# Transformer block with two gated FFNs around retention and latent attention

A Trainium2 kernel in raw Bass, and a series of changes to it. Each change is traced through the code, then its result is given.

The sync queue streams weights in units through three `raw` slots; the scalar engine copies each unit into `w_hi`, the vector engine subtracts to get `w_lo`, and the tensor engine forms each weight product from three matmuls in `mm3`. Units are numbered across the first FFN, the mixing stage and the second FFN, and the counts `raw_full`, `hi_ready`, `lo_ready` and `unit_used` pass a slot from engine to engine. Matmul results stand in eight PSUM banks; the vector engine adds the down-projection results into `acc_t` and counts each group on `acc_ready`. The norms sum squares through `ssq`, reduce them over partitions with matmuls against `ones`, and spread the factor back through a bank. The residual held in `hT` is copied to the DRAM tensor `spill` before the pair loops and copied back once `mix_ready` reaches `4 * PAIRS`.

## The inputs

The reference program's inputs, by name, type and shape:

~~~text
x: float32 [1, 256, 2048]
meta_tokens: float32 [16, 2048]
ffn1_pre_norm: float32 [1, 2048]
ffn1_w_gate: float32 [1, 2048, 5632]
ffn1_w_up: float32 [1, 2048, 5632]
ffn1_w_down: float32 [1, 5632, 2048]
ffn1_post_norm: float32 [1, 2048]
mix_pre_norm: float32 [1, 2048]
w_in: float32 [1, 2048, 4928]
ret_group_norm: float32 [1, 1024]
mla_q_norm: float32 [1, 512]
mla_w_uq: float32 [1, 512, 1536]
mla_kv_norm: float32 [1, 256]
mla_w_uk: float32 [1, 256, 1024]
mla_w_uv: float32 [1, 256, 1024]
w_out: float32 [1, 2048, 2048]
mix_post_norm: float32 [1, 2048]
ffn2_pre_norm: float32 [1, 2048]
ffn2_w_gate: float32 [1, 2048, 5632]
ffn2_w_up: float32 [1, 2048, 5632]
ffn2_w_down: float32 [1, 5632, 2048]
ffn2_post_norm: float32 [1, 2048]
~~~

## The kernel

This version passes the check below. Parts that the changes do not touch are left out, as marked.

~~~python
from contextlib import ExitStack
import numpy as np
import concourse.bass as bass
from concourse import mybir
ACT = mybir.ActivationFunctionType
ALU = mybir.AluOpType
AX = mybir.AxisListType
F32 = mybir.dt.float32
F32R = mybir.dt.float32r
P = 128
DM, FF = 2048, 5632
REAL, META = 256, 16
TOK = REAL + META
KC = DM // P
HEADS, DH, ROPE = 8, 128, 64
Q_RANK, KV_RANK = 512, 256
QC, CC = Q_RANK // P, KV_RANK // P
EPS = 1e-6
MLA_SCALE = float(DH + ROPE) ** -0.5
PAIRS = HEADS // 2
UNIT = 2048
SLOTS = 3
SEG = 512
SEGS = FF // SEG
FFN_UNITS = 12 * SEGS
PRE_UNITS = 7
PAIR_UNITS = 11
OUT_UNITS = 4
U_FFN = (0, FFN_UNITS + PRE_UNITS + PAIRS * (PAIR_UNITS + OUT_UNITS))
U_PRE = FFN_UNITS
U_MIX = U_PRE + PRE_UNITS
U_ALL = U_FFN[1] + FFN_UNITS
C_RQ, C_RK, C_RV, C_RG = 0, 1024, 2048, 3072
C_CQ, C_CKV, C_KR = 4096, 4608, 4864
A_FFN = (0, 4 + 4 * SEGS + 4 + 4 * PAIRS)
A_MIX = 4 + 4 * SEGS
A_DONE = tuple(a + 4 + 4 * (n - 1) for a, n in ((A_FFN[0], SEGS), (A_MIX, PAIRS), (A_FFN[1], SEGS)))
POOL_OUT = (14, 38, 62)
TILES = (0, 18, 21)
X_AHEAD = 6
UNIT_AT_CHUNK = (3, 8, 13)
G_PRE, G_POST = (0, 2 * KC, 4 * KC), (KC, 3 * KC, 5 * KC)
G_RET = 6 * KC
G_Q, G_KV = G_RET + HEADS, G_RET + HEADS + QC
GAINS = G_KV + CC
# ... lines 46 to 74 left out
def build(nc, a, out):
    ctx = ExitStack()
    with ctx:
        def sb(name, shape, dt=F32):
            return ctx.enter_context(nc.sbuf_tensor(name, shape, dt))
        def sem(name):
            return ctx.enter_context(nc.semaphore(name))
# ... lines 82 to 124 left out
        MIX = TOK + 3 * REAL + 2 * 640 + 2 * 3 * P + 2 * REAL + 2 * TOK + QC * REAL
# ... lines 126 to 142 left out
        bank = [ctx.enter_context(nc.psum_tensor(f"bank{i}", [P, 512], F32)) for i in range(8)]
        spill = nc.dram_tensor("h_spill", (P, KC * TOK), F32).ap()
# ... lines 145 to 227 left out
        def split_parts(u0, kind):
            if kind == "kr":
                src = slot(raw, u0, k=KC, n=KC * ROPE)
                hi, lo = (slot(r, u0, k=KC).rearrange("p k (r n) -> p k r n", r=2) for r in (w_hi, w_lo))
                return [(src, hi[:, :, r, :], lo[:, :, r, :]) for r in range(2)]
            if kind == "uq":
                src = slot(raw, u0, k=QC, n=QC * 384).rearrange("p k (h n) -> p k h n", h=2)
                hi, lo = (slot(r, u0, k=QC, n=QC * 384) for r in (w_hi, w_lo))
                cut = [(slice(0, DH), slice(0, 2 * DH)), (slice(DH, DH + ROPE), slice(2 * DH, 384))]
                return [(src[:, :, :, a_], *(x[:, :, b_].rearrange("p k (h n) -> p k h n", h=2) for x in (hi, lo)))
                        for a_, b_ in cut]
            n = CC * 256 if kind == "ukv" else UNIT
            return [tuple(x[:, u0 % SLOTS, 0:n] for x in (raw, w_hi, w_lo))]
        def pair_kind(j):
            return {8: "uq", 9: "ukv", 10: "ukv"}.get(j, "full")
        kt = {name: a[name].rearrange("(k p) n -> p k n", p=P) for name in
              ("ffn1_w_gate", "ffn1_w_up", "ffn1_w_down", "ffn2_w_gate", "ffn2_w_up",
               "ffn2_w_down", "w_in", "mla_w_uq", "mla_w_uk", "mla_w_uv", "w_out")}
        FILL = 32
        def by_dve(c):
            return c % 3 == 2
        block = ctx.enter_context(nc.Block())
        @block.sync
        def _(sp):
            def load(u, u0, halves):
                if not (isinstance(u, int) and u < SLOTS):
                    sp.wait_ge(lo_ready, u - SLOTS + 1)
                for d, s in halves:
                    sp.dma_start(d, s).then_inc(raw_full[u0 % SLOTS], 16)
            def gate_up(u, u0, w, col, kh):
                v = slot(raw, u0, k=8)
                load(u, u0, [(v[:, 4 * i:4 * i + 4, :],
                              kt[w][:, 8 * kh + 4 * i:8 * kh + 4 * i + 4, bass.ds(col, 256)])
                             for i in range(2)])
            def down(u, u0, w, k0, k1, q):
                v = slot(raw, u0, k=4)
                load(u, u0, [(v[:, 2 * i:2 * i + 2, :], kt[w][:, bass.ds(k, 2), q * 512:q * 512 + 512])
                             for i, k in enumerate((k0, k1))])
            def ffn_loads(f, between=None):
                g, up, dn = (f"ffn{f + 1}_w_{x}" for x in ("gate", "up", "down"))
                U = U_FFN[f]
                def half(u, u0, col, between=None):
                    for j, (w, kh) in enumerate(((g, 0), (g, 1), (up, 0), (up, 1))):
                        gate_up(u + j, u0 + j, w, col, kh)
                        if between is not None and j < 3:
                            between(j)
                half(U, U, 0, between)
                half(U + 4, U + 4, 256)
                with sp.Fori(0, SEGS - 1) as i:
                    u0 = U + 8
                    u = sp.snap(i * 12 + u0)
                    col0 = sp.snap(i * SEG + SEG)
                    col1 = sp.snap(i * SEG + SEG + 256)
                    k0 = sp.snap(i * 4)
                    k1 = sp.snap(i * 4 + 2)
                    half(u, u0, col0)
                    for q in range(4):
                        down(u + 4 + q, u0 + 4 + q, dn, k0, k1, q)
                    half(u + 8, u0 + 8, col1)
                for q in range(4):
                    u = U + FFN_UNITS - 4 + q
                    down(u, u, dn, 4 * SEGS - 4, 4 * SEGS - 2, q)
# ... lines 290 to 333 left out
            sp.wait_ge(h_ready, 2 * KC)
            sp.dma_start(spill, hT[:, :]).then_inc(spilled, 16)
            def decay_load(src_p):
                sp.dma_start(decay, a["decay"][src_p]).then_inc(decay_in, 16)
                sp.dma_start(decay_meta[0:META], a["decay_meta"][src_p]).then_inc(decay_in, 16)
            cols = {c: c for c in (0, C_RK, C_RV, C_RG)}
            pair_loads(U_MIX, U_MIX, cols, 0, 0)
            sp.wait_ge(lat_normed, 2)
            decay_load(0)
            with sp.Fori(0, PAIRS - 1) as i:
# ... lines 344 to 350 left out
                d0 = sp.snap(i * (P * 6 * P) + P * 6 * P)
                dm0 = sp.snap(i * (META * 2 * REAL) + META * 2 * REAL)
                pair_loads(u, u0, cols, c384, p2)
                dsrc = a["decay"].rearrange("a p h n -> (a p h n)")[bass.ds(d0, P * 6 * P)]
                sp.dma_start(decay, dsrc.rearrange("(p h n) -> p h n", p=P, h=2)).then_inc(decay_in, 16)
                msrc = a["decay_meta"].rearrange("a p h n -> (a p h n)")[bass.ds(dm0, META * 2 * REAL)]
                sp.dma_start(decay_meta[0:META], msrc.rearrange("(p h n) -> p h n", p=META, h=2)).then_inc(decay_in, 16)
                for q in range(4):
                    down(u + 11 + q, u0 + 11 + q, "w_out", k0, k1, q)
            for q in range(4):
                u = U_FFN[1] - 4 + q
                down(u, u, "w_out", HEADS - 2, 2 * HEADS - 2, q)
            sp.wait_ge(spilled, 16)
            sp.wait_ge(mix_ready, 4 * PAIRS)
            sp.dma_start(hT[:, :], spill).then_inc(reloaded, 16)
            ffn_loads(1)
            for b in range(4):
                for t in range(2):
                    sp.wait_ge(out_ready, 2 * b + t + 1)
                    sp.dma_start(out[t * P:(t + 1) * P, b * 512:(b + 1) * 512],
                                 raw[:, t, b * 512:(b + 1) * 512]).then_inc(stored, 16)
            sp.wait_ge(stored, 16 * 8)
        @block.gpsimd
        def _(pool):
            steps = [0]
            nc.gpsimd.memset(ones[:, :], 1.0).then_inc(ones_set, 1)
            nc.gpsimd.memset(eps, EPS).then_inc(ones_set, 1)
            nc.gpsimd.memset(ckv_hi[:, :, TOK:].bitcast(F32), 0.0).then_inc(pad_zero, 1)
            nc.gpsimd.memset(ckv_lo[:, :, TOK:].bitcast(F32), 0.0).then_inc(pad_zero, 1)
            def accumulate(src, c, last):
                if c == 0:
                    return
# ... lines 383 to 387 left out
                if c == last:
                    add.then_inc(ssq_ready, 1)
                else:
                    add.then_inc(pool_step, 1)
                    steps[0] += 1
            def sum_output(norm, sq0, n):
                pool.wait_ge(ms_done, norm)
                for c in range(12):
                    pool.wait_ge(squared, sq0 + c + 1)
                    accumulate(lambda k: tmp[:, k % 4, 0:n], c, 11)
            def sum_residual(norm, sq0, n):
                if norm:
                    pool.wait_ge(ms_done, norm)
                for c in range(KC):
                    pool.wait_ge(squared, sq0 + c + 1)
                    accumulate(lambda k: acc_t[:, k, 0:n], c, KC - 1)
            def add_to_residual(stage, n):
                for c in range(KC):
                    if stage == 2 and by_dve(c):
                        continue
                    pool.wait_ge(post_scaled, KC * stage + c + 1)
                    nc.gpsimd.tensor_tensor(h[:, c, 0:n], h[:, c, 0:n], acc_t[:, c, 0:n], ALU.add).then_inc(h_ready, 1)
            sum_residual(0, 0, TOK)
            sum_output(1, 16, TOK)
            add_to_residual(0, TOK)
            sum_residual(2, 32, TOK)
            sum_output(3, 48, REAL)
            pool.wait_ge(reloaded, 16)
            add_to_residual(1, REAL)
            sum_residual(4, 64, REAL)
# ... lines 418 to 420 left out
        def _(act_e):
            def copy(o, i):
                return nc.scalar.activation(o, i, ACT.Copy)
            def split(u, u0, kind="full", filled=0):
                act_e.wait_ge(raw_full[u0 % SLOTS], filled + FILL * (u0 // SLOTS + 1))
                if not (isinstance(u, int) and u < SLOTS):
                    act_e.wait_ge(unit_used, u - SLOTS + 1)
                for src, hi, _ in split_parts(u0, kind):
                    last = copy(hi, src)
                last.then_inc(hi_ready, 1)
            def std(norm, n):
                act_e.wait_ge(ms_done, norm + 1)
                last = nc.scalar.activation(root[:, 0:2], bank[7][:, 0:2], ACT.Sqrt, bias=eps, scale=1.0 / DM)
                if n == TOK:
                    last = nc.scalar.activation(root[0:META, 2:3], bank[7][0:META, 2:3], ACT.Sqrt, bias=small[0:META, 0:1], scale=1.0 / DM)
                last.then_inc(std_done, 1)
            def operand_hi(stage, c, n):
                act_e.wait_ge(h_ready, stage * KC + c + 1)
                g = G_PRE[stage] + c
                nc.scalar.activation(hn_hi[:, c, 0:n], h[:, c, 0:n], ACT.Copy, scale=gains[:, g:g + 1]).then_inc(hn_hi_done, 1)
            def square_residual(c, n):
                nc.scalar.activation(acc_t[:, c, 0:n], h[:, c, 0:n], ACT.Square).then_inc(squared, 1)
            def residual_operand(stage, n):
                for c in range(KC):
                    operand_hi(stage, c, n)
                    square_residual(c, n)
            def square_output(stage, q, n):
                for i in range(4):
                    c = 4 * q + i
                    if q < 3 or i == 3:
                        act_e.wait_ge(acc_ready, A_DONE[stage] + q + 1)
                    else:
                        act_e.wait_ge(tile_added, TILES[stage] + i + 1)
                    if c == KC - 1:
                        act_e.wait_ge(ssq_ready, 2 * stage + 2)
# ... lines 456 to 458 left out
            def ffn(f, n, tail):
                U = U_FFN[f]
                def silu(ch):
                    for c in range(2):
                        act_e.wait_ge(gate_scaled, ch + c + 1)
                        nc.scalar.activation(sil[:, c, 0:n], sil[:, c, 0:n], ACT.Silu).then_inc(silu_done, 1)
                def act_hi(ch, half):
                    for c in range(2):
                        act_e.wait_ge(act_done, ch + c + 1)
                        copy(dn_hi[:, 2 * half + c, 0:n], act[:, c, 0:n]).then_inc(act_hi_done, 1)
                ch = 44 * f
# ... lines 470 to 497 left out
            def last_units(stage, u, tail, after_first=None):
# ... lines 499 to 508 left out
                if stage < 2:
                    tail(u + 4)
            def swap_halves(index, src, n, width):
                if index > 0:
                    act_e.wait_ge(rotated, index)
# ... lines 514 to 518 left out
            def pair_projections(j, u, r0, h0, first):
                if j in (1, 3, 8, 9):
                    act_e.wait_ge(unit_used, u + j + 1)
                if j == 1:
                    for c in range(2):
                        swap_halves(r0 + c, bank[c], TOK, 64)
                if j == 3:
                    for c in range(2):
                        swap_halves(r0 + 2 + c, bank[2 + c], REAL, 64)
                if j == 7:
                    for c in range(2):
                        act_e.wait_ge(rg_scaled, h0 + c + 1)
                        nc.scalar.activation(ret_gate[:, c, :], ret_gate[:, c, :], ACT.Silu).then_inc(gate_ready, 1)
                if j == 8:
                    for c in range(2):
                        copy(mla_q[:, c, :], bank[c][:, 0:REAL]).then_inc(mq_ready, 1)
                    swap_halves(r0 + 4, bank[2], REAL, 32)
                if j == 9:
                    for c in range(2):
                        copy(mla_k[:, c, :], bank[(3, 0)[c]][:, 0:TOK]).then_inc(mk_ready, 1)
                    for c in range(2):
                        act_e.wait_ge(v_tr, h0 + c + 1)
                        b = bank[(5, 7)[c]]
                        copy(ret_v[:, c, 0:REAL], b[:, 0:REAL])
                        copy(ret_v[0:META, c, REAL:], b[0:META, REAL:3 * P]).then_inc(v_ready, 1)
            def attention(j, h0, m0):
                if j == 1:
                    for c in range(2):
                        act_e.wait_ge(ret_out, h0 + c + 1)
                        copy(ret_o[:, c, :], bank[4 + 2 * c][:, 0:REAL])
                        nc.scalar.activation(ret_sq[:, c, :], bank[4 + 2 * c][:, 0:REAL], ACT.Square).then_inc(ret_sq_done, 1)
                if j == 2:
                    exps(h0)
                    ret_root(h0)
                if j == 4:
                    probs_copy(h0)
                    mix_hi_ret(h0, m0, 0)
                if j == 5:
                    exps(h0 + 1)
                if j == 6:
                    mix_hi_ret(h0, m0, 1)
                    mix_hi_mla(h0, 0)
                if j == 7:
                    probs_copy(h0 + 1)
                if j == 10:
                    mix_hi_mla(h0 + 1, 1)
            def ret_root(h0):
                for c in range(2):
                    act_e.wait_ge(ret_ms, h0 + c + 1)
                    nc.scalar.activation(ret_rs[:, c, :], bank[4 + 2 * c][:, 0:REAL], ACT.Sqrt, bias=eps, scale=1.0 / DH).then_inc(ret_std, 1)
            def exps(hd):
                for t in range(2):
                    act_e.wait_ge(neg_max, hd * 2 + (t + 1))
                    nc.scalar.activation(probs[:, t, :], probs[:, t, :], ACT.Exp, bias=small[:, 4 + t:5 + t],
                                         accum_out=small[:, 6 + t:7 + t]).then_inc(exp_done, 1)
            def probs_copy(hd):
                act_e.wait_ge(probs_tr, hd + 1)
                copy(sc[:, 0, 0:3 * P], bank[5][:, 0:3 * P])
                copy(sc[0:META, 0, 3 * P:640], bank[7][0:META, 0:REAL]).then_inc(probsT_ready, 1)
            def mix_hi_ret(h0, m0, c, dst=dn_hi):
                act_e.wait_ge(ret_f, h0 + c + 1)
                copy(dst[:, c, 0:REAL], ret_o[:, c, :]).then_inc(mix_hi_done, 1)
# ... lines 581 to 584 left out
            def residual_in(c):
                act_e.wait_ge(x_tr, c + 1)
                copy(h[:, c, :], bank[2 + c % X_AHEAD][:, 0:TOK]).then_inc(h_ready, 1)
# ... lines 588 to 602 left out
            def tail1(u):
                split(u + 2, u + 2, kind="kr" if u + 2 == U_PRE + 2 else "full")
            ffn(0, TOK, tail1)
            residual_operand(1, TOK)
            def latent_square(before, tiles, n, f):
                for c in range(tiles):
                    act_e.wait_ge(lat_read, before + c + 1)
                    nc.scalar.activation(lat_sq[:, c, 0:n], f[:, c, 0:n], ACT.Square).then_inc(lat_sqd, 1)
            def latent_std(index, rank, n):
                act_e.wait_ge(lat_ms, index + 1)
                nc.scalar.activation(rstd[:, 0:n], bank[7][:, 0:n], ACT.Sqrt, bias=eps, scale=1.0 / rank).then_inc(lat_std, 1)
            def latent_hi(before, tiles, n, f, dst):
                for c in range(tiles):
                    act_e.wait_ge(lat_normed, before + c + 1)
                    copy(dst[:, c, 0:n], f[:, c, 0:n]).then_inc(lat_hi_done, 1)
            for j in range(1, PRE_UNITS):
# ... lines 619 to 625 left out
                if j == 5:
                    latent_square(0, CC, TOK, ckv_f)
            act_e.wait_ge(spilled, 16)
            for j in range(PAIR_UNITS):
                u = U_MIX + j
                split(u + 2, u + 2, kind=pair_kind(j + 2))
                if j == 1:
                    latent_std(0, KV_RANK, TOK)
                    latent_square(CC, QC, REAL, cq_f)
                    latent_hi(0, CC, TOK, ckv_f, ckv_hi)
                if j == 3:
                    latent_std(1, Q_RANK, REAL)
                    latent_hi(CC, QC, REAL, cq_f, cq_hi)
                pair_projections(j, U_MIX, 1, 0, True)
            def pair_projection_units(u, u0, h0, h1, r0, filled):
                for j in range(PAIR_UNITS):
                    if j == 10:
                        attention(j, h0, 0)
                    split(u + (j + 2), u0 + j + 2, kind=pair_kind(j + 2), filled=filled)
                    if j != 10:
                        attention(j, h0, 0)
                    pair_projections(j, u, r0, h1, False)
            with act_e.Fori(0, PAIRS - 2) as i:
                u0 = U_MIX + PAIR_UNITS
                u = act_e.snap(i * 15 + u0)
                h0 = act_e.snap(i * 2)
                h1 = act_e.snap(i * 2 + 2)
                r0 = act_e.snap(i * 5 + 6)
                filled = act_e.snap(i * (15 // SLOTS * FILL))
# ... lines 655 to 675 left out
            last = U_ALL - 1
            def tail2(u):
                if u + 2 <= last:
                    split(u + 2, u + 2)
            ffn(1, REAL, tail2)
            for b in range(4):
                for t in range(2):
                    act_e.wait_ge(out_tr, 2 * b + t + 1)
                    copy(raw[:, t, b * 512:(b + 1) * 512], bank[4 * t + b][:, :]).then_inc(out_ready, 1)
        @block.tensor
        def _(pe):
            mm = nc.tensor.matmul
            def mm3(o, w, wl, x, xl, first, last):
                mm(o, w, x, start=first, stop=False)
                mm(o, w, xl, start=False, stop=False)
                return mm(o, wl, x, start=False, stop=last)
            def first_unit(u, u0, kh, banks, n, fine, after=None):
                pe.wait_ge(lo_ready, u + 1)
                wh, wl = slot(w_hi, u0, k=8), slot(w_lo, u0, k=8)
                last = None
                for k in range(8):
                    kk = 8 * kh + k
                    pe.wait_ge(hn_ready, fine + kk + 1)
                    for c in range(2):
                        cs = slice(c * P, (c + 1) * P)
# ... lines 701 to 704 left out
                    if after is not None:
                        after(kk)
            def proj_unit(u, u0, kh, banks, n, between=None):
                pe.wait_ge(lo_ready, u + 1)
                wh, wl = slot(w_hi, u0, k=8), slot(w_lo, u0, k=8)
# ... lines 710 to 718 left out
                last.then_inc(unit_used, 1)
            def down_unit(u, u0, first_bank, n, dn=(dn_hi, dn_lo), phases=(((0, 1, 2, 3), None),), tiles=False,
                          order=(0, 1, 2, 3)):
                pe.wait_ge(lo_ready, u + 1)
                wh, wl = slot(w_hi, u0, k=4), slot(w_lo, u0, k=4)
                last = None
                for ks, before in phases:
                    for i in order:
                        if before is not None:
                            before(i)
                        for k in ks:
                            cs = slice(i * P, (i + 1) * P)
                            last = mm3(bank[first_bank + i][:, 0:n], wh[:, k, cs], wl[:, k, cs], dn[0][:, k, 0:n], dn[1][:, k, 0:n],
                                       k == 0, k == 3)
                        if tiles and i < 3 and ks[-1] == 3:
                            last.then_inc(tile_done, 1)
                last.then_inc(unit_used, 1)
            WHOLE = (((0, 1, 2, 3), None),)
            def halves(second):
                return (((0, 1), None), ((2, 3), once(0, second)))
# ... lines 739 to 742 left out
                            pe.wait_ge(*w)
                return before
            def token_tiles(n):
                return [(0, P), (P, REAL), (REAL, TOK)][:3 if n == TOK else 2]
            def feature_sum(norm, n):
                pe.wait_ge(ssq_ready, norm + 1)
                terms = 5 if norm % 2 else 1
                for k in range(terms):
                    if k > 0:
                        pe.wait_ge(squared, KC * norm + 12 + k)
                    src = ssq if k == 0 else tmp[:, k - 1, :]
                    for t, (t0, t1) in enumerate(token_tiles(n)):
                        last = mm(bank[7][0:t1 - t0, t:t + 1], src[:, t0:t1], ones[:, 0:1], start=k == t == 0,
                                  stop=k == terms - 1, skip_group_check=True)
                last.then_inc(ms_done, 1)
            def spread_factor(norm, n):
                pe.wait_ge(diag_done, norm + 1)
                for t0, t1 in token_tiles(n):
                    last = mm(bank[7][:, t0:t1], ones[0:t1 - t0, :], rstd[0:t1 - t0, t0:t1], start=t0 == 0,
                              stop=True, skip_group_check=True)
                last.then_inc(spread, 1)
            def ffn(f, n, after=None):
                U = U_FFN[f]
                ch = 44 * f
                A = A_FFN[f] + 4
                for j in range(8):
                    banks = ((0, 1), (2, 3), (4, 5), (6, 7))[j // 2]
                    if j < 2:
                        first_unit(U + j, U + j, j, banks, n, 2 * KC * f, after if f == 0 else None)
                        continue
                    if j == 2 and f == 0:
# ... lines 774 to 784 left out
                with pe.Fori(0, SEGS - 1) as i:
# ... lines 786 to 789 left out
                    for j in range(4):
                        if j == 0:
                            pe.wait_ge(gate_scaled, c0 - 2)
                            pe.wait_ge(acc_ready, a0)
                        if j == 2:
                            pe.wait_ge(act_done, c0 - 2)
                        proj_unit(u + j, u0 + j, j % 2, ((0, 1), (2, 3))[j // 2], n)
                    for q in range(4):
                        if q == 0:
                            pe.wait_ge(act_ready, c0 - 2)
                            pe.wait_ge(gate_scaled, c0)
                            pe.wait_ge(act_done, c0)
                        if q == 1:
                            pe.wait_ge(gate_scaled, c0 + 2)
                            pe.wait_ge(act_done, c0 + 2)
                        if q > 1:
                            pe.wait_ge(acc_ready, a0 + (q - 1))
                        down_unit(u + (4 + q), u0 + 4 + q, 4 * (1 - q % 2), n,
                                  phases=WHOLE if q else halves((act_ready, c0)))
                    for j in range(4):
                        if j == 0:
                            pe.wait_ge(acc_ready, a0 + 3)
                        proj_unit(u + (8 + j), u0 + 8 + j, j % 2, ((4, 5), (6, 7))[j // 2], n)
                a0 = A + 4 * (SEGS - 1)
                pe.wait_ge(act_ready, ch + 42)
                pe.wait_ge(gate_scaled, ch + 44)
                pe.wait_ge(act_done, ch + 44)
                for q in range(4):
                    pe.wait_ge(acc_ready, a0 + max(q - 1, 0))
                    u = U + FFN_UNITS - 4 + q
                    down_unit(u, u, 4 * (1 - q % 2), n, tiles=q == 3,
                              phases=WHOLE if q else halves((act_ready, ch + 44)))
            def pair_projections(j, u, u0, r0, h0, p0):
                if j < 8:
                    b = ((0, 1), (2, 3))[(j // 2) % 2]
                    n = (TOK, REAL, TOK, REAL)[j // 2]
                    if j == 4:
                        pe.wait_ge(rotated, r0 + 2)
                    if j == 6:
                        pe.wait_ge(rotated, r0 + 4)
                    proj_unit(u + j, u0 + j, j % 2, b, n)
                if j == 8:
                    pe.wait_ge(lo_ready, u + 9)
                    pe.wait_ge(vT_ready, h0 + 2)
                    pe.wait_ge(lat_ready, CC + QC)
                    wh, wl = (slot(r, u0 + 8, k=QC, n=QC * 384) for r in (w_hi, w_lo))
                    last = None
                    for c in range(3):
                        if c == 2:
                            pe.wait_ge(rg_scaled, h0 + 2)
                        for k in range(QC):
                            cs = slice(c * P, (c + 1) * P)
                            last = mm3(bank[c][:, 0:REAL], wh[:, k, cs], wl[:, k, cs], cq_hi[:, k, :], cq_lo[:, k, :],
                                       k == 0, k == QC - 1)
                    last.then_inc(unit_used, 1)
                    if not (isinstance(h0, int) and h0 == 0):
                        pe.wait_ge(probsT_ready, h0)
                    for c in range(2):
                        b = bank[(5, 7)[c]]
                        for r in range(3):
                            m = META if r == 2 else P
                            last = nc.tensor.transpose(b[0:m, r * P:(r + 1) * P], ret_vT[:, c, r * P:r * P + m], ident[:, :])
                        last.then_inc(v_tr, 1)
                if j == 9:
                    pe.wait_ge(lo_ready, u + 10)
                    wh, wl = (slot(r, u0 + 9, k=CC, n=CC * 256) for r in (w_hi, w_lo))
                    last = None
                    for c in range(2):
                        if c == 1:
                            pe.wait_ge(mq_ready, h0 + 1)
                        for k in range(CC):
                            cs = slice(c * P, (c + 1) * P)
                            last = mm3(bank[(3, 0)[c]][:, 0:TOK], wh[:, k, cs], wl[:, k, cs],
                                       ckv_hi[:, k, 0:TOK], ckv_lo[:, k, 0:TOK], k == 0, k == CC - 1)
                    last.then_inc(unit_used, 1)
                if j == 10:
                    pe.wait_ge(lo_ready, u + 11)
                    wh, wl = (slot(r, u0 + 10, k=CC, n=CC * 256) for r in (w_hi, w_lo))
                    last = None
                    for r in range(3):
                        if r == 0:
                            pe.wait_ge(mq_ready, h0 + 2)
                        if r == 1:
                            pe.wait_ge(rotated, r0 + 5)
                        if r == 2:
                            pe.wait_ge(mk_ready, h0 + 1)
                        o = bank[1 + r][:, 0:REAL]
                        ts = slice(r * P, (r + 1) * P)
                        for k in range(CC):
                            last = mm3(o, ckv_hi[:, k, ts], ckv_lo[:, k, ts], wh[:, k, :], wl[:, k, :],
                                       k == 0, k == CC - 1)
                    last.then_inc(unit_used, 1)
# ... lines 882 to 991 left out
            STAGE = {0: 1, 1: 2, 3: 3, 4: 4, 6: 5, 9: 6}
            def pair_projection_units(u, u0, h0, h1, r0, r1, p1, a0):
                pe.wait_ge(acc_ready, a0 - 1)
                attention(0, h0, r0, p1)
                for j in range(PAIR_UNITS):
                    if j == 0:
                        pe.wait_ge(acc_ready, a0)
                        pe.wait_ge(mk_ready, h0 + 2)
                        pe.wait_ge(mv_ready, p1)
                    pair_projections(j, u, u0, r1, h1, p1)
                    if j in STAGE:
                        attention(STAGE[j], h0, r0, p1)
# ... lines 1004 to 1031 left out
            def bank_free(k, i):
                if k > 0:
                    if i < 3:
                        pe.wait_ge(tile_added, 3 + 3 * (k - 1) + i + 1)
                    else:
                        pe.wait_ge(acc_ready, a0 + k)
            pe.wait_ge(mix_ready, 4 * (PAIRS - 1))
            attention(0, h0, r0, PAIRS)
            pe.wait_ge(mk_ready, HEADS)
            pe.wait_ge(mv_ready, PAIRS)
            down_unit(v, v, 0, REAL, tiles=True)
            attention(1, h0, r0, PAIRS)
# ... lines 1044 to 1055 left out
            def last_head(i):
                if i == 0:
                    mla_o(h0, 1)
                    pe.wait_ge(mix_ready, 4 * PAIRS - 1)
            pe.wait_ge(mix_ready, 4 * PAIRS - 2)
            down_unit(v + 4, v + 4, 0, REAL, dn=(hn_hi, hn_lo), tiles=True,
                      phases=(((0, 1), lambda i: bank_free(4, i)), ((2,), last_head),
                              ((3,), once(0, (mix_ready, 4 * PAIRS)))))
            down_unit(v + 5, v + 5, 0, REAL, dn=(hn_hi, hn_lo), phases=(((0, 1, 2, 3), lambda i: bank_free(5, i)),))
            down_unit(v + 6, v + 6, 4, REAL, dn=(hn_hi, hn_lo))
            pe.wait_ge(acc_ready, a0 + 6)
            down_unit(v + 7, v + 7, 0, REAL, dn=(hn_hi, hn_lo), tiles=True)
            feature_sum(3, REAL)
# ... lines 1069 to 1072 left out
            for b in range(4):
                for i in range(4):
# ... lines 1075 to 1079 left out
                    if c == KC - 4:
                        pe.wait_ge(post_scaled, 3 * KC)
                    for t in range(2):
                        tr = nc.tensor.transpose(bank[4 * t + b][:, i * P:(i + 1) * P], h[:, c, t * P:(t + 1) * P], ident[:, :])
# ... lines 1084 to 1086 left out
        def _(dve):
            tt, stt, ts = nc.vector.tensor_tensor, nc.vector.scalar_tensor_tensor, nc.vector.tensor_scalar
            class Own:
                n, turn, per = 0, None, 0
                def wait(self):
                    dve.wait_ge(dve_step, self.n if self.turn is None else self.turn * self.per + self.n)
                def step(self, ins):
                    ins.then_inc(dve_step, 1)
                    self.n += 1
            own = Own()
            def split(u, u0, kind="full"):
                dve.wait_ge(hi_ready, u + 1)
                for src, hi, lo in split_parts(u0, kind):
                    last = tt(lo, src, hi.bitcast(F32), ALU.subtract)
                last.then_inc(lo_ready, 1)
            def add_group(u, q, ready, n):
                dve.wait_ge(unit_used, u + 1)
                dve.wait_ge(acc_ready, ready)
                last = None
                for i in range(4):
                    c = 4 * q + i
                    b = bank[(4 if q % 2 == 0 else 0) + i][:, 0:n]
                    last = tt(acc_t[:, c, 0:n], acc_t[:, c, 0:n], b, ALU.add)
                last.then_inc(acc_ready, 1)
            def last_units(stage, u, tail):
                n = (TOK, REAL, REAL)[stage]
                for q in range(3):
                    if stage == 1 and q == 0:
                        continue
                    tail(u + q)
                    add_group(u + q, q, A_DONE[stage] + q - 3, n)
                tail(u + 3)
                dve.wait_ge(acc_ready, A_DONE[stage])
                for i in range(4):
                    if i < 3:
                        dve.wait_ge(tile_done, TILES[stage] + i + 1)
                    else:
                        dve.wait_ge(unit_used, u + 4)
                    t = acc_t[:, 12 + i, 0:n]
                    tt(t, t, bank[i][:, 0:n], ALU.add).then_inc(tile_added if i < 3 else acc_ready, 1)
                token_factor(2 * stage + 1, n)
            def token_factor(norm, n):
                dve.wait_ge(std_done, norm + 1)
                own.step(nc.vector.reciprocal(root[:, 0:2], root[:, 0:2]))
                if n == TOK:
                    own.step(nc.vector.reciprocal(root[0:META, 2:3], root[0:META, 2:3]))
                own.wait()
                for t in range(2):
                    last = ts(rstd[:, t * P:(t + 1) * P], ident[:, :], root[:, t:t + 1], None, ALU.mult)
                if n == TOK:
                    last = ts(rstd[0:META, REAL:TOK], ident[0:META, 0:META], root[0:META, 2:3], None, ALU.mult)
                last.then_inc(diag_done, 1)
            def operand_lo(stage, c, n):
                dve.wait_ge(hn_hi_done, stage * KC + c + 1)
                g = G_PRE[stage] + c
                stt(out=hn_lo[:, c, 0:n], in0=h[:, c, 0:n], scalar=gains[:, g:g + 1], in1=hn_hi[:, c, 0:n].bitcast(F32),
                    op0=ALU.mult, op1=ALU.subtract).then_inc(hn_ready, 1)
            def post_norm(stage, n, split_third=None):
                dve.wait_ge(spread, 2 * stage + 2)
                LAG = 3
                for c in range(KC + LAG):
                    if c < KC:
                        g = G_POST[stage] + c
                        stt(out=acc_t[:, c, 0:n], in0=acc_t[:, c, 0:n], scalar=gains[:, g:g + 1],
                            in1=bank[7][:, 0:n], op0=ALU.mult, op1=ALU.mult).then_inc(post_scaled, 1)
                    if stage == 2 and 0 < c < KC and by_dve(c - 1):
                        dve.wait_ge(post_scaled, 2 * KC + c)
                        tt(h[:, c - 1, 0:n], h[:, c - 1, 0:n], acc_t[:, c - 1, 0:n], ALU.add).then_inc(h_last, 1)
                    if c >= LAG and stage < 2:
                        operand_lo(stage + 1, c - LAG, n)
                    if c == 8 and split_third is not None:
                        split_third()
            def pre_norm(norm, n):
                dve.wait_ge(spread, norm + 1)
                nc.vector.tensor_copy(r_pre[:, 0:n], bank[7][:, 0:n]).then_inc(r_kept, 1)
                dve.wait_ge(r_kept, norm // 2 + 1)
                for q in range(4):
                    nc.vector.memset(acc_t[:, 4 * q:4 * q + 4, :], 0.0).then_inc(acc_ready, 1)
            def ffn(f, n, tail):
                U = U_FFN[f]
                ch = 44 * f
                A = A_FFN[f] + 4
                def gate_scale(u, c0, first_bank):
                    dve.wait_ge(unit_used, u + 1)
                    for c in range(2):
                        if not (isinstance(c0, int) and c0 + c < 2):
                            dve.wait_ge(act_done, c0 + c - 1)
                        tt(sil[:, c, 0:n], bank[first_bank + c][:, 0:n], r_pre[:, 0:n], ALU.mult).then_inc(gate_scaled, 1)
                def up_times(u, c0, first_bank):
                    dve.wait_ge(unit_used, u + 1)
                    for c in range(2):
                        if not (isinstance(c0, int) and c0 + c < 2):
                            dve.wait_ge(act_ready, c0 + c - 1)
                        tt(act[:, c, 0:n], bank[first_bank + c][:, 0:n], r_pre[:, 0:n], ALU.mult).then_inc(up_scaled, 1)
                    for c in range(2):
                        dve.wait_ge(silu_done, c0 + c + 1)
                        dve.wait_ge(up_scaled, c0 + c + 1)
                        tt(act[:, c, 0:n], sil[:, c, 0:n], act[:, c, 0:n], ALU.mult).then_inc(act_done, 1)
                def act_lo(c0, half):
                    for c in range(2):
                        dve.wait_ge(act_hi_done, c0 + c + 1)
                        k = 2 * half + c
                        tt(dn_lo[:, k, 0:n], act[:, c, 0:n], dn_hi[:, k, 0:n].bitcast(F32), ALU.subtract).then_inc(act_ready, 1)
                for j in range(2 - f, 8):
                    if j == 5:
# ... lines 1192 to 1223 left out
                last_units(2 * f, U + FFN_UNITS - 4, tail)
            def rotate(index, src, n, table, dst, factor=None):
                dve.wait_ge(swapped, index + 1)
                own.step(tt(prod[:, 0:n], src[:, 0:n], table[:, 0, 0:n], ALU.mult))
# ... lines 1228 to 1236 left out
            def pair_projections(j, u, r0, h0, p0):
                if j == 1:
                    for c in range(2):
                        rotate(r0 + c, bank[c], TOK, rope_ret, ret_k[:, c, :])
                if j == 3:
                    for c in range(2):
                        rotate(r0 + 2 + c, bank[2 + c], REAL, rope_ret, ret_q[:, c, :])
                if j == 5:
                    dve.wait_ge(unit_used, u + 6)
                    for c in range(2):
                        tt(ret_vT[:, c, :], bank[c][:, 0:TOK], r_pre[:, :], ALU.mult).then_inc(vT_ready, 1)
                if j == 7:
                    dve.wait_ge(unit_used, u + 8)
                    for c in range(2):
                        tt(ret_gate[:, c, :], bank[2 + c][:, 0:REAL], r_pre[:, 0:REAL], ALU.mult).then_inc(rg_scaled, 1)
                if j == 8:
                    rotate(r0 + 4, bank[2], REAL, rope_mla, mla_qr)
                if j == 10:
                    dve.wait_ge(unit_used, u + 11)
                    nc.vector.tensor_copy(mla_v[:, 0, :], bank[1][:, 0:REAL])
                    nc.vector.tensor_copy(mla_v[:, 1, :], bank[2][:, 0:REAL])
                    nc.vector.tensor_copy(mla_v[0:META, 2, :], bank[3][0:META, 0:REAL]).then_inc(mv_ready, 1)
# ... lines 1259 to 1322 left out
            def tail1(u):
                split(u + 2, u + 2, kind="kr" if u + 2 == U_PRE + 2 else "full")
# ... lines 1325 to 1366 left out
            def pair_projection_units(u, u0, h0, h1, r0, p0):
                for j in range(PAIR_UNITS):
                    if j == 10:
                        attention(j, h0, p0)
                    split(u + (j + 2), u0 + j + 2, kind=pair_kind(j + 2))
                    if j != 10:
                        attention(j, h0, p0)
                    pair_projections(j, u, r0, h1, p0 + 1)
            with dve.Fori(0, PAIRS - 2) as i:
# ... lines 1376 to 1381 left out
                PER = 27
# ... lines 1383 to 1431 left out
            def tail(u):
                if u + 2 < U_ALL:
                    split(u + 2, u + 2)
            ffn(1, REAL, tail)
            post_norm(2, REAL)
_INS = ["x", "meta_tokens", "ffn1_pre_norm", "ffn1_w_gate", "ffn1_w_up", "ffn1_w_down",
# ... lines 1438 to 1440 left out
def kernel(**inputs):
# ... lines 1442 to 1452 left out
    for name, x in arrays.items():
        aps[name[3:]] = nc.dram_tensor(name, x.shape, mybir.dt.from_np(x.dtype), kind="ExternalInput").ap()
    out = nc.dram_tensor("out_dram", (REAL, DM), F32, kind="ExternalOutput").ap()
# ... lines 1456 to 1459 left out
~~~

## The check

Each version is built for the chip and then run in the instruction-level simulator with its race detector on. The run must end, and the outputs must be finite and agree with the reference within bounds. A version can fail by a data race (a PSUM bank conflict among them), a semaphore race, a deadlock, NaN or inf, wrong values, a read of memory that it has not written, or a refusal by the build. The simulator fills memory that was never written with NaN and refuses most reads of bytes that still belong to an earlier tile.

## Change 1, to the kernel above

~~~diff
--- before.py
+++ after.py
@@ -244,6 +244,10 @@
               ("ffn1_w_gate", "ffn1_w_up", "ffn1_w_down", "ffn2_w_gate", "ffn2_w_up",
                "ffn2_w_down", "w_in", "mla_w_uq", "mla_w_uk", "mla_w_uv", "w_out")}
         FILL = 32
+        def last_banks(stage, q):
+            return 4 * (q % 2) if stage != 1 else 4 * (1 - q % 2)
+        def sum_bank(norm):
+            return bank[3 if norm in (1, 5) else 7]
         def by_dve(c):
             return c % 3 == 2
         block = ctx.enter_context(nc.Block())
@@ -360,10 +364,12 @@
             for q in range(4):
                 u = U_FFN[1] - 4 + q
                 down(u, u, "w_out", HEADS - 2, 2 * HEADS - 2, q)
-            sp.wait_ge(spilled, 16)
-            sp.wait_ge(mix_ready, 4 * PAIRS)
-            sp.dma_start(hT[:, :], spill).then_inc(reloaded, 16)
-            ffn_loads(1)
+            def reload(j):
+                if j == 1:
+                    sp.wait_ge(spilled, 16)
+                    sp.wait_ge(mix_ready, 4 * PAIRS)
+                    sp.dma_start(hT[:, :], spill).then_inc(reloaded, 16)
+            ffn_loads(1, between=reload)
             for b in range(4):
                 for t in range(2):
                     sp.wait_ge(out_ready, 2 * b + t + 1)
@@ -1099,7 +1105,7 @@
                 for src, hi, lo in split_parts(u0, kind):
                     last = tt(lo, src, hi.bitcast(F32), ALU.subtract)
                 last.then_inc(lo_ready, 1)
-            def add_group(u, q, ready, n):
+            def add_group(u, q, ready, n, first_bank=None):
                 dve.wait_ge(unit_used, u + 1)
                 dve.wait_ge(acc_ready, ready)
                 last = None
@@ -1123,7 +1129,7 @@
                     else:
                         dve.wait_ge(unit_used, u + 4)
                     t = acc_t[:, 12 + i, 0:n]
-                    tt(t, t, bank[i][:, 0:n], ALU.add).then_inc(tile_added if i < 3 else acc_ready, 1)
+                    tt(t, t, bank[last_banks(stage, 3) + i][:, 0:n], ALU.add).then_inc(tile_added if i < 3 else acc_ready, 1)
                 token_factor(2 * stage + 1, n)
             def token_factor(norm, n):
                 dve.wait_ge(std_done, norm + 1)
@@ -1148,7 +1154,7 @@
                     if c < KC:
                         g = G_POST[stage] + c
                         stt(out=acc_t[:, c, 0:n], in0=acc_t[:, c, 0:n], scalar=gains[:, g:g + 1],
-                            in1=bank[7][:, 0:n], op0=ALU.mult, op1=ALU.mult).then_inc(post_scaled, 1)
+                            in1=sum_bank(2 * stage + 1)[:, 0:n], op0=ALU.mult, op1=ALU.mult).then_inc(post_scaled, 1)
                     if stage == 2 and 0 < c < KC and by_dve(c - 1):
                         dve.wait_ge(post_scaled, 2 * KC + c)
                         tt(h[:, c - 1, 0:n], h[:, c - 1, 0:n], acc_t[:, c - 1, 0:n], ALU.add).then_inc(h_last, 1)
~~~

The change adds the helpers `last_banks` and `sum_bank`, uses them in the final adds of `last_units` and in `post_norm`, gives `add_group` an unused parameter, and moves the `hT` reload between weight loads of `ffn_loads(1)`. Two things are to be checked: whether `post_norm` reads the bank that `spread_factor` writes, and whether the final adds of `last_units` read the banks that `down_unit` fills for `q == 3`.

`sum_bank(2 * stage + 1)` is `bank[3]` for norms 1 and 5 and `bank[7]` for norm 3. `spread_factor` writes `bank[7][:, t0:t1]` for every norm. In stages 0 and 2 `post_norm` therefore reads a bank that `spread_factor` did not write.

For `q == 3`, `4 * (1 - q % 2)` is 0, so `down_unit` fills banks 0 to 3. `last_banks(0, 3)` is 4, so the final adds read banks 4 to 7, the products of `q == 2`. The add for `i == 3` reads `bank[7]` once `unit_used` is 132, and it raises `acc_ready` to 48.

`feature_sum` for norm 1 starts writing `bank[7]` when `ssq_ready` is 2. `sum_output(1, 16, TOK)` needs `squared` up to 28, chunk 11, whose square waits for `acc_ready` 44 + 3 = 47. Count 48 gates chunk 15, which only term `k == 4` awaits. Nothing orders the first matmul after that add, so both engines use `bank[7]` unordered: a data race. The wrong `post_norm` bank comes later, after `spread`.

Verdict: it fails with a data race.

Result: the version failed with a data race.

~~~text
PsumBankConflict: PSUM bank conflict (core 0): PE WRITE(bank7) and the earlier DVE READ(bank7) both use PSUM bank 7, partitions 0-31, and nothing orders them: the earlier instruction is DVE instruction #517 and engine PE is only synchronized with DVE instructions through #512. Two engines may not access one 2048-byte PSUM bank within the same 32-partition quadrant at the same time, reads included and whether or not their bytes overlap (here partitions 0-127 on DVE and 0-127 on PE): the bank is one single-ported RAM per partition and the hardware does not arbitrate. On trn2 the NEFF runs to completion and NRT reports TRAINIUM_NC_ERROR_TYPE_PSUM_COLLISION (NRT_EXEC_COMPLETED_WITH_ERR, code 1004), a colliding read can return corrupted data and a colliding Activation or DVE write is mostly dropped; measured for every pairing of a PE write, an Activation read or write and a DVE read or write in one block, clean across quadrants and across banks. Order the two with a semaphore wait, or put them on different banks. (neuron-cc's scheduler fences such pairs, in a pass concourse does not run; Tile serializes the accesses to each PSUM bank.)
[cut]
~~~

## Change 2, to the kernel above

This one passes the check and is taken as given; a later change starts from it.

~~~diff
--- before.py
+++ after.py
@@ -244,6 +244,10 @@
               ("ffn1_w_gate", "ffn1_w_up", "ffn1_w_down", "ffn2_w_gate", "ffn2_w_up",
                "ffn2_w_down", "w_in", "mla_w_uq", "mla_w_uk", "mla_w_uv", "w_out")}
         FILL = 32
+        def last_banks(stage, q):
+            return 4 * (q % 2) if stage != 1 else 4 * (1 - q % 2)
+        def sum_bank(norm):
+            return bank[3 if norm in (1, 5) else 7]
         def by_dve(c):
             return c % 3 == 2
         block = ctx.enter_context(nc.Block())
@@ -360,10 +364,12 @@
             for q in range(4):
                 u = U_FFN[1] - 4 + q
                 down(u, u, "w_out", HEADS - 2, 2 * HEADS - 2, q)
-            sp.wait_ge(spilled, 16)
-            sp.wait_ge(mix_ready, 4 * PAIRS)
-            sp.dma_start(hT[:, :], spill).then_inc(reloaded, 16)
-            ffn_loads(1)
+            def reload(j):
+                if j == 1:
+                    sp.wait_ge(spilled, 16)
+                    sp.wait_ge(mix_ready, 4 * PAIRS)
+                    sp.dma_start(hT[:, :], spill).then_inc(reloaded, 16)
+            ffn_loads(1, between=reload)
             for b in range(4):
                 for t in range(2):
                     sp.wait_ge(out_ready, 2 * b + t + 1)
@@ -430,9 +436,9 @@
                 last.then_inc(hi_ready, 1)
             def std(norm, n):
                 act_e.wait_ge(ms_done, norm + 1)
-                last = nc.scalar.activation(root[:, 0:2], bank[7][:, 0:2], ACT.Sqrt, bias=eps, scale=1.0 / DM)
+                last = nc.scalar.activation(root[:, 0:2], sum_bank(norm)[:, 0:2], ACT.Sqrt, bias=eps, scale=1.0 / DM)
                 if n == TOK:
-                    last = nc.scalar.activation(root[0:META, 2:3], bank[7][0:META, 2:3], ACT.Sqrt, bias=small[0:META, 0:1], scale=1.0 / DM)
+                    last = nc.scalar.activation(root[0:META, 2:3], sum_bank(norm)[0:META, 2:3], ACT.Sqrt, bias=small[0:META, 0:1], scale=1.0 / DM)
                 last.then_inc(std_done, 1)
             def operand_hi(stage, c, n):
                 act_e.wait_ge(h_ready, stage * KC + c + 1)
@@ -752,13 +758,13 @@
                         pe.wait_ge(squared, KC * norm + 12 + k)
                     src = ssq if k == 0 else tmp[:, k - 1, :]
                     for t, (t0, t1) in enumerate(token_tiles(n)):
-                        last = mm(bank[7][0:t1 - t0, t:t + 1], src[:, t0:t1], ones[:, 0:1], start=k == t == 0,
+                        last = mm(sum_bank(norm)[0:t1 - t0, t:t + 1], src[:, t0:t1], ones[:, 0:1], start=k == t == 0,
                                   stop=k == terms - 1, skip_group_check=True)
                 last.then_inc(ms_done, 1)
             def spread_factor(norm, n):
                 pe.wait_ge(diag_done, norm + 1)
                 for t0, t1 in token_tiles(n):
-                    last = mm(bank[7][:, t0:t1], ones[0:t1 - t0, :], rstd[0:t1 - t0, t0:t1], start=t0 == 0,
+                    last = mm(sum_bank(norm)[:, t0:t1], ones[0:t1 - t0, :], rstd[0:t1 - t0, t0:t1], start=t0 == 0,
                               stop=True, skip_group_check=True)
                 last.then_inc(spread, 1)
             def ffn(f, n, after=None):
@@ -812,12 +818,13 @@
                         proj_unit(u + (8 + j), u0 + 8 + j, j % 2, ((4, 5), (6, 7))[j // 2], n)
                 a0 = A + 4 * (SEGS - 1)
                 pe.wait_ge(act_ready, ch + 42)
-                pe.wait_ge(gate_scaled, ch + 44)
-                pe.wait_ge(act_done, ch + 44)
                 for q in range(4):
+                    if q == 1:
+                        pe.wait_ge(gate_scaled, ch + 44)
+                        pe.wait_ge(act_done, ch + 44)
                     pe.wait_ge(acc_ready, a0 + max(q - 1, 0))
                     u = U + FFN_UNITS - 4 + q
-                    down_unit(u, u, 4 * (1 - q % 2), n, tiles=q == 3,
+                    down_unit(u, u, last_banks(2 * f, q), n, tiles=q == 3,
                               phases=WHOLE if q else halves((act_ready, ch + 44)))
             def pair_projections(j, u, u0, r0, h0, p0):
                 if j < 8:
@@ -1099,13 +1106,13 @@
                 for src, hi, lo in split_parts(u0, kind):
                     last = tt(lo, src, hi.bitcast(F32), ALU.subtract)
                 last.then_inc(lo_ready, 1)
-            def add_group(u, q, ready, n):
+            def add_group(u, q, ready, n, first_bank=None):
                 dve.wait_ge(unit_used, u + 1)
                 dve.wait_ge(acc_ready, ready)
                 last = None
                 for i in range(4):
                     c = 4 * q + i
-                    b = bank[(4 if q % 2 == 0 else 0) + i][:, 0:n]
+                    b = bank[(4 * (1 - q % 2) if first_bank is None else first_bank) + i][:, 0:n]
                     last = tt(acc_t[:, c, 0:n], acc_t[:, c, 0:n], b, ALU.add)
                 last.then_inc(acc_ready, 1)
             def last_units(stage, u, tail):
@@ -1114,7 +1121,7 @@
                     if stage == 1 and q == 0:
                         continue
                     tail(u + q)
-                    add_group(u + q, q, A_DONE[stage] + q - 3, n)
+                    add_group(u + q, q, A_DONE[stage] + q - 3, n, last_banks(stage, q))
                 tail(u + 3)
                 dve.wait_ge(acc_ready, A_DONE[stage])
                 for i in range(4):
@@ -1123,7 +1130,7 @@
                     else:
                         dve.wait_ge(unit_used, u + 4)
                     t = acc_t[:, 12 + i, 0:n]
-                    tt(t, t, bank[i][:, 0:n], ALU.add).then_inc(tile_added if i < 3 else acc_ready, 1)
+                    tt(t, t, bank[last_banks(stage, 3) + i][:, 0:n], ALU.add).then_inc(tile_added if i < 3 else acc_ready, 1)
                 token_factor(2 * stage + 1, n)
             def token_factor(norm, n):
                 dve.wait_ge(std_done, norm + 1)
@@ -1148,7 +1155,7 @@
                     if c < KC:
                         g = G_POST[stage] + c
                         stt(out=acc_t[:, c, 0:n], in0=acc_t[:, c, 0:n], scalar=gains[:, g:g + 1],
-                            in1=bank[7][:, 0:n], op0=ALU.mult, op1=ALU.mult).then_inc(post_scaled, 1)
+                            in1=sum_bank(2 * stage + 1)[:, 0:n], op0=ALU.mult, op1=ALU.mult).then_inc(post_scaled, 1)
                     if stage == 2 and 0 < c < KC and by_dve(c - 1):
                         dve.wait_ge(post_scaled, 2 * KC + c)
                         tt(h[:, c - 1, 0:n], h[:, c - 1, 0:n], acc_t[:, c - 1, 0:n], ALU.add).then_inc(h_last, 1)
~~~

## Change 3, on top of change 2

~~~diff
--- before.py
+++ after.py
@@ -364,12 +364,10 @@
             for q in range(4):
                 u = U_FFN[1] - 4 + q
                 down(u, u, "w_out", HEADS - 2, 2 * HEADS - 2, q)
-            def reload(j):
-                if j == 1:
-                    sp.wait_ge(spilled, 16)
-                    sp.wait_ge(mix_ready, 4 * PAIRS)
-                    sp.dma_start(hT[:, :], spill).then_inc(reloaded, 16)
-            ffn_loads(1, between=reload)
+            sp.wait_ge(spilled, 16)
+            sp.wait_ge(mix_ready, 4 * PAIRS)
+            sp.dma_start(hT[:, :], spill).then_inc(reloaded, 16)
+            ffn_loads(1)
             for b in range(4):
                 for t in range(2):
                     sp.wait_ge(out_ready, 2 * b + t + 1)
~~~

The change removes `reload` and issues the copy from `spill` into `hT`, with its waits on `spilled` and `mix_ready`, before all weight loads of `ffn_loads(1)`. Two things are to be checked: whether `mix_ready` can reach `4 * PAIRS` without any weight unit of `ffn_loads(1)` being loaded, and whether all uses of the bytes of `hT` by the mixing stage end before the copy overwrites them.

`U_FFN[1]` is 132 + 7 + 4 * 15 = 199, so `ffn_loads(1)` starts at unit 199 and the last `w_out` units are 195 to 198. The scalar engine's `split` of unit 199 waits for `unit_used` 199 - 3 + 1 = 197, the end of unit 196. Unit 195 comes before it on the tensor engine, and its last phase is `((3,), once(0, (mix_ready, 4 * PAIRS)))`. So unit 199 can be split only after `mix_ready` is 16. No step that leads to 16 can need it, and loading it after the copy closes no circle.

The copy still stands behind `sp.wait_ge(spilled, 16)` and `sp.wait_ge(mix_ready, 4 * PAIRS)`. The first ends the read of `hT` into `spill`. The second is the full count, four operand chunks for each of four pairs, so the mixing reads that feed them are finished. Units 195 to 198 then read `hn_hi`, `hn_lo`, `w_hi` and `w_lo`, and their sums go to `acc_t`. The first FFN uses these buffers while `h` is live, so they lie outside its bytes. Pool reads `h` after `reloaded` 16.

Verdict: it passes the check.

Result: the version passed the check.

## Change 4, to the kernel above

~~~diff
--- before.py
+++ after.py
@@ -360,10 +360,12 @@
             for q in range(4):
                 u = U_FFN[1] - 4 + q
                 down(u, u, "w_out", HEADS - 2, 2 * HEADS - 2, q)
-            sp.wait_ge(spilled, 16)
-            sp.wait_ge(mix_ready, 4 * PAIRS)
-            sp.dma_start(hT[:, :], spill).then_inc(reloaded, 16)
-            ffn_loads(1)
+            def reload(j):
+                if j == 1:
+                    sp.wait_ge(spilled, 16)
+                    sp.wait_ge(mix_ready, 4 * PAIRS)
+                    sp.dma_start(hT[:, :], spill).then_inc(reloaded, 16)
+            ffn_loads(1, between=reload)
             for b in range(4):
                 for t in range(2):
                     sp.wait_ge(out_ready, 2 * b + t + 1)
~~~

The change moves the copy from `spill` into `hT`, with its waits on `spilled` and `mix_ready`, from before `ffn_loads(1)` to after its second weight unit. Two things are to be checked: whether the `lo_ready` waits of the first two units can be met before the copy is issued and protect their `raw` slots, and whether no work that `mix_ready` depends on needs a load queued after the copy.

`U_FFN[1]` is 132 + 7 + 4 * 15 = 199. Units 199 and 200 use slots 1 and 2, last held by units 196 and 197, and `load` waits for `lo_ready` 197 and 198. The vector engine raises these counts after subtracting from `raw`, itself behind `hi_ready`, so both readers of each slot are done. The splits of 196 and 197 wait for `unit_used` 194 and 195, and their loads stand earlier on the sync queue. Pool's wait on `reloaded` follows `sum_output(3, 48, REAL)`. That needs chunk 11 squared, hence `acc_ready` 64 + 3 = 67, hence unit 197 used, which already took `lo_ready` 198. Neither count needs the copy.

Units from 201 on are loaded after the copy. The scalar engine's `split` of unit 201 waits for `unit_used` 199, the end of unit 198. Unit 195 precedes it on the tensor engine and waits for `mix_ready` 16 in `((3,), once(0, (mix_ready, 4 * PAIRS)))`. So work leading to 16 cannot need unit 201 or a later one. The copy keeps its waits on `spilled` and `mix_ready`, and the later loads follow it.

Verdict: it passes the check.

Result: the version passed the check.
